# A change to a kernel

A Trainium2 kernel in raw Bass. Each change is traced through the code before it is run; then its result is given, and at the end why.

## The inputs

From the reference program:

~~~python
D_MODEL = 1024
BATCH = 1
SEQ = 256
DEPTH = 2
D_FF = 2816
NORM_EPS = 1e-6
LRU_WIDTH = 512
LRU_HEADS = 8
LRU_HEAD_DIM = LRU_WIDTH // LRU_HEADS
LRU_CONV_WIDTH = 4
LRU_C = 8.0
MLA_HEADS = 8
QK_NOPE_DIM = 64
QK_ROPE_DIM = 32
V_HEAD_DIM = 64
Q_LORA_RANK = 384
KV_LORA_RANK = 256
ROPE_THETA = 10000.0
Q_BLOCK = 128
CONV_CH = 512
CONV_WIDTH = 31
N_BRANCH = 3
IN_A = 2 * LRU_WIDTH
IN_B = Q_LORA_RANK + KV_LORA_RANK + QK_ROPE_DIM
IN_C = 2 * CONV_CH
IN_G = N_BRANCH * D_MODEL
D_IN = IN_A + IN_B + IN_C + IN_G
MAX_POS_OFFSET = 4096
N_HEADS = 16
HEAD_DIM = 64
ATTN_WIDTH = N_HEADS * HEAD_DIM
DILATED_PATTERNS = ((128, 1), (512, 4), (2048, 16))
N_GROUPS = len(DILATED_PATTERNS)
FOX_Q_BLOCK = 128
ROT_DIM = HEAD_DIM // 4
ROPE_THETA_2 = 500000.0
D_FF_2 = -(-8 * D_MODEL // (3 * 256)) * 256
RMS_EPS = 1e-6
NEG_INF = -1e30
N_MIXERS = 2
N_A_LAYERS = (DEPTH + 1) // 2
N_B_LAYERS = DEPTH // 2
_drawn_inputs = setup_inputs
def setup_inputs(seed=0):
    out = dict(first_inputs(seed))
    for name, value in second_inputs(seed + 1).items():
        if name != "x":
            out[name + "_2"] = value
    return out
def setup_inputs(seed=0):
    import zlib
    import numpy as np
    out = dict(_drawn_inputs(seed))
    spreads = {}
    factors = {'ffn1_norm': 3.658,
     'mix_norm': 2.968,
     'lru_b_gate': 8.0,
     'q_norm': 8.0,
     'kv_norm': 8.0,
     'conv_ln_g': 3.847,
     'conv_ln_b': 3.898,
     'ffn2_norm': 4.258,
     'a_norm_2': 6.989,
     'b_norm_2': 6.551,
     'ffn_norm_2': 2.667,
     'final_norm_2': 2.667}
    for name, (base, spread) in spreads.items():
        noise = np.random.default_rng([zlib.crc32(name.encode()), seed]).standard_normal(out[name].shape)
        drawn = base * np.exp(spread * noise) if base else spread * noise
        out[name] = __import__('jax').numpy.asarray(drawn.astype(out[name].dtype))
    for name, factor in factors.items():
        out[name] = (out[name] * factor).astype(out[name].dtype)
    return out
~~~

## The kernel

This version passes the check below. Parts that the changes do not touch are left out, as marked.

~~~python
from contextlib import ExitStack
import numpy as np
import concourse.bass as bass
from concourse import mybir
F32, F32R, BF16, I32 = mybir.dt.float32, mybir.dt.float32r, mybir.dt.bfloat16, mybir.dt.int32
ACT, ALU = mybir.ActivationFunctionType, mybir.AluOpType
AX = mybir.AxisListType.X
P = 128
S, D, DEPTH = 256, 1024, 2
RB = S // P
KT = D // P
FF = 2816
UNITS = FF // 256
W = 512
# ... lines 15 to 18 left out
HD, NH, GROUPS, ROT = 64, 16, 3, 16
# ... lines 20 to 29 left out
PAIRS = NH // 2
CHUNKS_OF_PAIR = [(t, g) for t in "qkv" for g in range(GROUPS)]
# ... lines 32 to 35 left out
def dil_run(u, kinds):
    at = [n for n, c in enumerate(dil_chunks(u)) if c[1] in kinds]
# ... lines 38 to 54 left out
FOX_TURNS = (NORM_TURNS + [(f"{qk}{n}", "act" if n % 2 == 0 else "dve") for qk in "qk" for n in range(8)]
             + [(f"o{n}", "split") for n in range(4)])
MIX_UNITS = [("glu", 2, "act"), ("val", 2, "act"), ("pa0", 2, "act"), ("pa1", 2, "act"), ("pb0", 2, "dve"), ("pb1", 1, "dve"),
             ("g00", 2, "dve"), ("uq0", 1, "act"), ("uq1", 1, "act"), ("uk", 1, "act"), ("uv", 0, "act"),
             ("g01", 2, "dve"), ("y00", 1, "dve"), ("y01", 1, "dve"),
             ("g10", 2, "dve"), ("g11", 2, "dve"), ("g20", 2, "dve"), ("g21", 2, "dve"),
# ... lines 61 to 67 stand in the diff
        self.names = [n for n, *_ in items]
        self.kind = {n: k for n, *_, k in items}
        self.items = items
    def place(self, name):
        return self.names.index(name)
    def upto(self, name, *kinds):
        return sum(self.kind[n] in kinds for n in self.names[:self.place(name) + 1])
# ... lines 75 to 78 left out
def turn_counts(turns):
    o = Order(turns)
    return {"turn": len(turns), "thi": o.total("split"), "tdve": o.total("split", "dve"), "tact": o.total("act")}
def unit_counts(units):
    o = Order(units)
    return {"unit": len(units), "udve": o.total("dve", "both"), "uact": o.total("act", "both"), "slot": sum(n for _, n, _ in units)}
COUNTS = {
    "ffn": {"slot": 3 * UNITS, **turn_counts(FFN_TURNS), "x": 4, "norm": 1, "ffn": 1, "gain": 1},
    "mix": {**unit_counts(MIX_UNITS), **turn_counts(MIX_TURNS), "x": 4, "norm": 1, "mix": 1, "gain": 1},
    "fin": {"x": 4, "norm": 1},
    "dil": {**unit_counts(DIL_UNITS), **turn_counts(DIL_TURNS), "x": 4, "norm": 1, "head": NH, "gain": 1},
    "fox": {**unit_counts(FOX_UNITS), **turn_counts(FOX_TURNS), "x": 4, "norm": 1, "head": NH, "gain": 1},
}
KEYS = ("slot", "turn", "thi", "tdve", "tact", "x", "norm", "gain", "ffn", "unit", "udve", "uact", "mix", "head")
LAYER = ("ffn", "mix", "ffn")
TAIL = ("dil", "ffn", "fox", "ffn", "fin")
class Base:
    def __init__(self, at, layer, first, final, ffn_scale):
        self.ffn_scale, self.layer = ffn_scale, layer
        self.first, self.final = first, final
        self.next, self.early = None, False
        self.by_residue = self.loads_final_gain = False
        self.slot, self.unit, self.udve, self.uact = at["slot"], at["unit"], at["udve"], at["uact"]
        self.turn, self.thi, self.tdve, self.tact = at["turn"], at["thi"], at["tdve"], at["tact"]
        self.x, self.norm, self.gain, self.ffn, self.mix, self.head = (at[k] for k in ("x", "norm", "gain", "ffn", "mix", "head"))
        self.ring, self.third = at["slot"] % 3, at["slot"] // 3
def bases():
    assert all(COUNTS[p].get("turn", 0) % 2 == 0 for p in COUNTS)
    at, phases = dict.fromkeys(KEYS, 0), []
    for n, p in enumerate(LAYER * DEPTH + TAIL):
        in_layers = n < len(LAYER) * DEPTH
        phases.append((p, Base(at, n // len(LAYER), first=in_layers and n % len(LAYER) == 0,
                               final=n >= len(LAYER) * DEPTH + len(TAIL) - 2, ffn_scale=0.5 if in_layers else 1.0)))
        at = {k: at[k] + COUNTS[p].get(k, 0) for k in KEYS}
    for (before, b), (p, after) in zip(phases, phases[1:]):
        after.by_residue = p == "dil"
# ... lines 115 to 134 left out
def program(nc, w_stream, gains, vecs, gate_w, chunks, b_f, fins, consts, x_in, positions, out):
    ctx = ExitStack()
    with ctx:
        def sb(name, shape, dt=F32):
            return ctx.enter_context(nc.sbuf_tensor(name, shape, dt))
        def sem(name):
            return ctx.enter_context(nc.semaphore(name))
# ... lines 142 to 158 left out
        psum = ctx.enter_context(nc.psum_tensor("psum", [P, 8, W], F32))
# ... lines 160 to 168 left out
        ss, rs, rs8, ss4, rs4 = sm(2), sm(2), sm(2), sm(4), sm(4)
        mhalf, lsc, lexp, lt = sm(8), sm(4), sm(4), sm(20)
        negmax, den, rden = sm(32), sm(32), sm(32)
        posf, bf_bc = sm(2), sm(NH)
# ... lines 173 to 215 left out
        x_q, x_k = region(0, RB, NH, HD + 2), region(2112, RB, NH, HD + 2)
# ... lines 217 to 221 left out
        x_lf = region(17664, 6, RB * NH)
        rscr = [region(o_junk + 256 * n, RB, MH, 16) for n in range(4)]
        loaded = [sem(f"loaded{r}") for r in range(3)]
        hi_done, lo_done, slot_used = sem("hi_done"), sem("lo_done"), sem("slot_used")
        turned, thi, tdve, tact = sem("turned"), sem("turn_hi"), sem("turn_dve"), sem("turn_act")
        x_done, ss_done, r_done = sem("x_done"), sem("ss_done"), sem("r_done")
        silu_done, h_row, ffn_out = sem("silu_done"), sem("h_row_done"), sem("ffn_out_in_psum")
        udve, uact = sem("unit_out_dve"), sem("unit_out_act")
# ... lines 230 to 261 left out
        bank = lambda b: psum[:, b]
        pair = lambda u: psum[:, 2 * (u % 2):2 * (u % 2) + 2]
        tbank = lambda t: psum[:, 6 + t % 2]
# ... lines 265 to 268 left out
            return (b.ring + i) % 3
        def third(b, i):
            return b.third + (b.ring + i) // 3
        def product_in(eng, b, units, name):
            eng.wait_ge(slot_used, b.slot + units.slots_upto(name))
        def unit_products(eng, b, j):
            eng.wait_ge(slot_used, b.slot + (2 if isinstance(j, int) and j == 0 else j * 3 + 1))
        def gate_up(b, j):
            if isinstance(j, int) and j == 0:
                return pair(1 if b.final else 0)
            return psum[:, 4:6]
# ... lines 280 to 285 stand in the diff
            return psum[:, 4 + t // 2, (t % 2) * S:(t % 2 + 1) * S]
        def lru_gate(t):
            return psum[:, 6 + t // 2, (t % 2) * S:(t % 2 + 1) * S]
        def place(groups, bank0, h, rb):
            n = groups * (rb + 1) * P
            if groups == 1:
                return psum[:, bank0 + h % 2, rb * P:rb * P + n]
            if rb == 0:
                return psum[:, {4: 4, 6: 5}[bank0], 0:n]
            first_bank = {4: 2, 6: 6}[bank0]
            return psum[:, first_bank:first_bank + 2].rearrange("p a b -> p (a b)")[:, 0:n]
# ... lines 297 to 303 left out
        def scores(groups, h, rb):
            return place(groups, 4, h, rb)
        def turned_p(groups, h, rb):
            return place(groups, 6, h, rb)
        def buffers(groups):
            return 2 if groups == 1 else 1
        def output_lag(groups):
            return 4 if groups == 1 else 2
        def o_banks(groups, round_):
            return psum[:, 2 - 2 * (round_ % 2):4 - 2 * (round_ % 2)] if groups == 1 else psum[:, 0:2]
        def by_token(b, ap):
            return ap.rearrange("p (m c) -> p c m", c=4) if b.by_residue else ap
        def in_order(b, ap):
            return ap.rearrange("p (c m) -> p c m", c=4) if b.by_residue else ap
        def dil_tiles(u, group):
            pair_, t, g = dil_chunks(u)[group[0]]
            first = "qk".index(t) * GROUPS + g
            return d_T[pair_ % 3][:, first:first + len(group)], [dil_chunks(u)[n][1] for n in group]
# ... lines 322 to 326 left out
        def dil_turned_out(first):
            return psum[:, dil_bank(first), 0:P].rearrange("p (c m) -> p c m", c=2)
# ... lines 329 to 333 left out
        def _(sp):
# ... lines 335 to 347 left out
            sp.dma_start(bf_bc, b_f.partition_broadcast(P)).then_inc(rest_in, 16)
            sp.dma_start(gain_f[:], gains[sum("gain" in COUNTS[p] for p, _ in phases)]).then_inc(rest_in, 16)
            def load(b, i, more=0):
                sp.wait_ge(lo_done, b.slot + more + (i + 1))
                src = w_stream[bass.ds(b.slot + more + (i + 3), 1)].rearrange("a p n -> (a p) n")
                sp.dma_start(raw[:, ring(b, i)], src).then_inc(loaded[ring(b, i)], 16)
            def next_gain(b):
                sp.wait_ge(tdve, b.tdve + 4)
                src = gains[bass.ds(b.gain + 1, 1)].rearrange("a p n -> (a p) n")
                sp.dma_start(gain[:], src).then_inc(gain_in, 16)
            def ffn(b):
                for i in range(8):
                    load(b, i)
                if not b.final:
# ... lines 362 to 367 left out
                if b.loads_final_gain:
                    sp.wait_ge(x_done, b.x + 4)
                    sp.dma_start(gfin, fins[1 if b.final else 0].partition_broadcast(P)).then_inc(fin_in, 16)
# ... lines 371 to 400 left out
        def _(act):
            def split(b, i, more=0, thirds=0):
                r = ring(b, i + 2)
                act.wait_ge(loaded[r], (third(b, i + 2) + thirds - (ring(b, i + 2) == 0)) * 16 + 16)
                if not (i == 0 and isinstance(more, int)):
                    act.wait_ge(slot_used, b.slot + more + i)
# ... lines 407 to 447 left out
            def attention(b, heads, h0, groups, p_rows, p_cols, tail=lambda h: None):
                lag = buffers(groups)
                def turned_out(h):
# ... lines 451 to 453 left out
                    if groups == 1:
                        act.activation(p_cols[h % 2], psum[:, 6 + h % 2, 0:3 * P], ACT.Copy).then_inc(pt_act, 1)
# ... lines 456 to 469 left out
            def unit_wait(b, plan, name):
                product_in(act, b, plan, name)
            def ffn(b):
# ... lines 473 to 483 left out
                def silu(j):
                    unit_products(act, b, j)
                    for rb in range(RB):
                        act.activation(f_sg[:, rb], gate_up(b, j)[:, rb, 0:256], ACT.Silu, scale=rs[:, rb:rb + 1]).then_inc(silu_done, 1)
# ... lines 488 to 492 left out
                def unit(j, ahead=3):
                    split(b, -1, more=j * 3, thirds=j)
                    h_hi(j - 1)
                    split(b, 0, more=j * 3, thirds=j)
                    silu(j)
                    if ahead == 3:
                        split(b, 1, more=j * 3, thirds=j)
# ... lines 500 to 520 left out
            def mix(b):
                plan, units, M = Order(MIX_TURNS), Order(MIX_UNITS), b.mix
                done = [0]
                def upto(i):
                    while done[0] <= i:
                        split(b, done[0])
                        done[0] += 1
# ... lines 528 to 535 left out
                def rows(name, dst, scale):
                    if name == "uk":
                        act.wait_ge(uk_in, M + 1)
                    else:
                        unit_wait(b, units, name)
# ... lines 541 to 575 left out
                def turned_out(p):
                    for h in (2 * p, 2 * p + 1):
# ... lines 578 to 580 left out
                        act.activation(ptm[h % 2], psum[:, 6 + h % 2, 0:3 * P], ACT.Copy).then_inc(mla_pt, 1)
                def o_hi(p):
                    act.wait_ge(mla_pv, M * MPAIRS + p + 1)
                    act.activation(latT[:, 0, p], psum[:, 6, 0:S], ACT.Copy).then_inc(mla_hi, 1)
# ... lines 585 to 701 left out
            def dil(b):
# ... lines 703 to 710 left out
                def rows(u):
                    c0, c1 = (n * P for n in dil_run(u, "qk"))
                    unit_wait(b, units, f"u{u}")
# ... lines 714 to 746 left out
                for k in range(2 * NDIL):
                    u, half = divmod(k, 2)
# ... lines 749 to 780 left out
            def fox(b):
                plan = Order(FOX_TURNS)
                units = Order(FOX_UNITS)
                done = [0]
                def upto(i):
                    while done[0] <= i:
                        split(b, done[0])
                        done[0] += 1
# ... lines 789 to 795 left out
                act.activation(x_lf[:, 1], x_lf[:, 0], ACT.Exp, scale=-1.0).then_inc(fox_act, 1)
                upto(2)
                def heads_out(t, dst, half):
                    for n in range(4 * half, 4 * half + 4, 2):
# ... lines 800 to 802 left out
                for t, row, dst, scale in (("q", x_q, x_qT, rs8), ("k", x_k, x_kT, rs)):
                    for n in range(2):
                        u = units.place(f"{t}{n}")
                        unit_wait(b, units, f"{t}{n}")
                        for rb in range(RB):
                            ins = act.activation(row[:, rb, 8 * n:8 * n + 8, 0:HD], pair(u)[:, rb].rearrange("p (h d) -> p h d", d=HD),
                                                 ACT.Copy, scale=scale[:, rb:rb + 1])
                        ins.then_inc(uact, 1)
                        if t == "q" and n == 0:
                            act.wait_ge(fox_pe, 1)
# ... lines 813 to 821 stand in the diff
                upto(13)
                for n in range(2, 4):
                    hi_turns(b, plan, f"o{n}", xTh[:, 2 * n:2 * n + 2])
                upto(COUNTS["fox"]["slot"] - 2)
                next_norm(b)
                upto(COUNTS["fox"]["slot"] - 1)
            def fin(b):
# ... lines 829 to 835 left out
                def out_left(rb):
                    act.wait_ge(r_done, b.norm + rb + 1)
                    act.wait_ge(xg_done, 4 + 2 * rb + 2)
                    act.activation(x[:, rb, 0:W], d_x[:, rb, 0:W], ACT.Copy, scale=rs[:, rb:rb + 1]).then_inc(out_act, 1)
# ... lines 840 to 851 left out
        def _(dve):
            TS, TT, STT = dve.tensor_scalar, dve.tensor_tensor, dve.scalar_tensor_tensor
            def split(b, i, more=0):
                r = ring(b, i + 2)
                dve.wait_ge(hi_done, b.slot + more + (i + 3))
# ... lines 857 to 865 left out
            def norm_lo(b, half):
                for n in (2 * half, 2 * half + 1):
                    dve.wait_ge(thi, b.thi + (n + 1))
                    for i in range(2):
                        t = 2 * n + i
                        ins = STT(in_order(b, xTl[:, t]), by_token(b, tbank(n)[:, i * S:(i + 1) * S]), gain[:, t:t + 1],
                                  in_order(b, xTh[:, t].bitcast(F32)), ALU.mult, ALU.subtract)
                    ins.then_inc(tdve, 1)
            def lo_turns(b, plan, name, lo, hi, gains_=None, at_=None):
# ... lines 875 to 877 left out
                if gains_ is None:
                    TT(lo, src[:, 0:tiles * S].rearrange("p (t s) -> p t s", s=S), hi.bitcast(F32), ALU.subtract).then_inc(tdve, 1)
                else:
                    for i in range(tiles):
                        ins = STT(lo[:, i], src[:, i * S:(i + 1) * S], gains_[i], hi[:, i].bitcast(F32), ALU.mult, ALU.subtract)
                    ins.then_inc(tdve, 1)
            def copy_turn(b, plan, name, dst, parts):
                dve.wait_ge(turned, b.turn + (plan.place(name) + 1))
                dve.tensor_copy(dst, tbank(plan.place(name))[0:parts].rearrange("p (t s) -> p t s", s=S)).then_inc(tdve, 1)
# ... lines 887 to 904 left out
            def residual(u0, scale, ready, quarters):
                for c, rb in quarters:
                    ready(c, rb)
                    xs = x[:, rb, c * W:(c + 1) * W]
                    STT(xs, pair(u0 + c)[:, rb], scale, xs, ALU.mult, ALU.add).then_inc(x_done, 1)
# ... lines 910 to 951 left out
            def unit_wait(b, plan, name):
                product_in(dve, b, plan, name)
            def ffn(b):
# ... lines 955 to 971 left out
                def h_lo(j):
                    for rb in range(RB):
                        dve.wait_ge(thi, b.thi + j * 2 + (5 + rb))
                        rows = slice(rb * P, (rb + 1) * P)
                        TT(h_of(b, j, 1)[:, :, rows], psum[:, 6 + rb, 0:256].rearrange("p (t s) -> p t s", s=P),
                           h_of(b, j, 0)[:, :, rows].bitcast(F32), ALU.subtract).then_inc(tdve, 1)
                def unit(j, ahead=3):
                    split(b, -1, more=j * 3)
                    h_lo(j - 1)
                    split(b, 0, more=j * 3)
                    h_rows(j)
                    if ahead == 3:
                        split(b, 1, more=j * 3)
# ... lines 985 to 991 left out
                def ready(c, rb):
                    if c == 1 and rb == 1:
                        dve.wait_ge(slot_used, b.slot + 3 * UNITS)
# ... lines 995 to 1019 left out
            def mix(b):
                plan, units, M = Order(MIX_TURNS), Order(MIX_UNITS), b.mix
                done = [0]
                def upto(i):
                    while done[0] <= i:
                        split(b, done[0])
                        done[0] += 1
# ... lines 1027 to 1046 left out
                def biased(name, c, dst):
                    u, n = units.place(name), CHUNKS[c][1]
                    unit_wait(b, units, name)
# ... lines 1050 to 1053 left out
                    ins.then_inc(udve, 1)
# ... lines 1055 to 1061 left out
                def merge(n):
                    name, c = f"y{n // 2}{n % 2}", n % 2
                    unit_wait(b, units, name)
                    dve.wait_ge(g_sig, M * 6 + (n + 1))
                    cols, g, y = slice(c * W, (c + 1) * W), g_row[:, G_BUFFER[n]], pair(units.place(name))
                    if n < 2:
                        TT(merged[:, :, cols], y, g, ALU.mult).then_inc(udve, 1)
# ... lines 1069 to 1071 left out
                    TT(g, y, g, ALU.mult).then_inc(udve, 1)
                    dve.drain()
                    TT(merged[:, :, cols], merged[:, :, cols], g, ALU.add).then_inc(merged_done if n >= 4 else merged_two, 1)
# ... lines 1075 to 1098 left out
                def o_lo(p):
                    dve.wait_ge(mla_hi, M * MPAIRS + p + 1)
                    TT(latT[:, 1, p], psum[:, 6, 0:S], latT[:, 0, p].bitcast(F32), ALU.subtract).then_inc(mla_lo, 1)
                dve.wait_ge(vec_in, M * 16 + 16)
                lam = vec_("lam", 0, 4)
                STT(lt[:, 0:4], lam, -1.0, lam, ALU.mult, ALU.max).then_inc(lam_dve, 1)
# ... lines 1105 to 1118 left out
                for n in range(2):
# ... lines 1120 to 1124 left out
                    ins.then_inc(tdve, 1)
# ... lines 1126 to 1208 left out
                TT(cacc, cacc, over(psum[:, 4, 0:S], 4), ALU.subtract).then_inc(cent_done, 1)
                upto(26)
                dve.wait_ge(var_in, M + 1)
                TS(crs[:, 0], psum[:, 5, 0:S], EPS, None, ALU.add).then_inc(vare_done, 1)
# ... lines 1213 to 1235 left out
                ready = lambda c, rb: dve.wait_ge(slot_used, b.slot + 35 + c)
# ... lines 1237 to 1240 left out
            def dil(b):
                plan, units = Order(DIL_TURNS), Order(DIL_UNITS)
                norm_lo(b, 1)
                def v_out(u):
# ... lines 1245 to 1254 left out
                    ins.then_inc(udve, 1)
                def tiles_out(u, n):
# ... lines 1257 to 1265 left out
                    if len(set(kinds)) == 1:
                        TS(dst, src, HD ** -0.5 if kinds[0] == "q" else 1.0, None, ALU.mult).then_inc(tdve, 1)
                    else:
                        TS(dst[:, 0], src[:, 0], HD ** -0.5, None, ALU.mult)
                        dve.tensor_copy(dst[:, 1], src[:, 1]).then_inc(tdve, 1)
# ... lines 1271 to 1290 left out
                dve.tensor_copy(rs_res, psum[:, 4, 0:RB]).then_inc(rs_moved, 1)
                dve.drain()
                for k in range(2, 2 * NDIL):
                    u, half = divmod(k, 2)
# ... lines 1295 to 1306 left out
                    if half and u:
# ... lines 1308 to 1326 left out
                def ready(c, rb):
                    dve.wait_ge(slot_used, b.slot + k + 3 + c)
                def normed_residual(c):
                    for rb in range(RB):
                        ready(c, rb)
                        cols = slice(c * W, (c + 1) * W)
                        STT(x[:, rb, cols], d_x[:, rb, cols], rs_f[:, rb:rb + 1], pair(units.place("wo0") + c)[:, rb],
                            ALU.mult, ALU.add).then_inc(x_done, 1)
# ... lines 1335 to 1338 left out
            def fox(b):
                plan, units = Order(FOX_TURNS), Order(FOX_UNITS)
                done = [0]
                def upto(i):
                    while done[0] <= i:
                        split(b, done[0])
                        done[0] += 1
                if not b.early:
                    norm_lo(b, 0)
# ... lines 1348 to 1357 stand in the diff
                dve.wait_ge(fox_act, 1)
                TS(x_lf[:, 2], x_lf[:, 2], 0.0, None, ALU.min)
                log1p(x_lf[:, 3], x_lf[:, 1], x_lf[:, 4], x_lf[:, 5], x_lf[:, 0], (-1.0, x_lf[:, 2])).then_inc(fox_dve, 1)
                for idx, (t, dst) in enumerate((("q", x_qT), ("q", x_qT), ("k", x_kT), ("k", x_kT))):
                    half = idx % 2
                    upto(2 * idx + 3)
                    for n in range(4 * half + 1, 4 * half + 4, 2):
                        copy_turn(b, plan, f"{t}{n}", dst[0:HD + 2, 2 * n:2 * n + 2], HD + 2)
                def v_out(n):
                    unit_wait(b, units, f"v{n}")
                    for rb in range(RB):
                        ins = TS(x_v[:, rb, n * W:(n + 1) * W], pair(units.place(f"v{n}"))[:, rb], rs[:, rb:rb + 1], None, ALU.mult)
                    ins.then_inc(udve, 1)
# ... lines 1371 to 1373 left out
                def more(h):
                    if h == 1:
                        v_out(1)
                    if h == NH:
                        for n in range(2):
                            lo_turns(b, plan, f"o{n}", xTl[:, 2 * n:2 * n + 2], xTh[:, 2 * n:2 * n + 2], at_=4 + n)
                attention(b, NH, 0, 1, x_pt, x_o, more=more)
# ... lines 1381 to 1383 left out
                def ready(c, rb):
                    dve.wait_ge(slot_used, b.slot + last + c)
# ... lines 1386 to 1390 left out
            def fin(b):
                for rb in range(RB):
                    dve.wait_ge(r_done, b.norm + rb + 1)
                    dve.drain()
                    TS(x[:, rb, W:], d_x[:, rb, W:], rs[:, rb:rb + 1], None, ALU.mult).then_inc(out_dve, 1)
# ... lines 1396 to 1401 left out
        def _(pool):
            TS, TT = pool.tensor_scalar, pool.tensor_tensor
# ... lines 1404 to 1406 left out
            def rms(b):
# ... lines 1408 to 1412 left out
                TS(rs8, rs, HD ** -0.5, None, ALU.mult).then_inc(r_done, 1)
            def double_rms(b):
# ... lines 1415 to 1429 left out
                TT(rs, rs, rs_f, ALU.mult).then_inc(r_done, 1)
# ... lines 1431 to 1438 left out
            def mix(b):
# ... lines 1440 to 1459 left out
                def with_conv_bias(c):
# ... lines 1461 to 1467 left out
                    TT(merged[:, :, cols], merged[:, :, cols], bias_g, ALU.add).then_inc(bias_merged, 1)
                    pool.drain()
                wait(tdve, b.tdve + plan.upto("val1", "split", "dve"))
# ... lines 1471 to 1511 left out
            def fox(b):
                wait(x_done, b.x + 4)
                pool.memset(x_q[:, :, :, HD:HD + 1], 1.0)
                pool.memset(x_k[:, :, :, HD + 1:HD + 2], 1.0).then_inc(fox_ones, 1)
# ... lines 1516 to 1550 left out
            TS(ang[:, 1], ang[:, 1], -1.0, np.pi / 2, ALU.mult, ALU.add).then_inc(trig_pool, 1)
# ... lines 1552 to 1571 left out
        def _(pe):
            def use(b, i, kts, cols, hi, lo, ready, dst, start, stop, more=0, order=None, done=None):
                r = ring(b, i)
                first = isinstance(i, int) and isinstance(more, int) and b.slot + more + i == 0
                if not first:
                    pe.wait_ge(lo_done, b.slot + more + (i + 1))
                for n, (kt, at_) in enumerate(kts):
                    if first and n < 3:
                        pe.wait_ge(piece_lo, n + 1)
                    elif first:
                        pe.wait_ge(lo_done, 1)
                    ready(kt)
                    for rb in range(RB):
                        rows = slice(rb * P, (rb + 1) * P)
                        for k, (s, w) in enumerate(((hi, whi), (hi, wlo), (lo, whi))):
                            ins = pe.matmul(dst(rb), s(kt)[:, rows], w[:, r, at_:at_ + cols],
                                            start=start and n == 0 and k == 0, stop=stop and n == len(kts) - 1 and k == 2)
                return ins
            def norm_turn(b, n):
                pe.wait_ge(x_done, b.x + (2 if n < 2 else 4))
                if n >= 2 or b.early:
                    pe.wait_ge(tdve, b.tdve + (n - 1))
# ... lines 1594 to 1601 left out
            def x_ready(b):
                def ready(kt):
                    if kt == 2:
                        norm_turn(b, 2)
                        norm_turn(b, 3)
                    if kt % 2 == 0:
                        pe.wait_ge(tdve, b.tdve + (kt // 2 + 1))
                return ready
            xh, xl = (lambda kt: xTh[:, kt]), (lambda kt: xTl[:, kt])
            never = lambda kt: None
            def ffn(b):
                if not b.early:
                    norm_turns(b)
                def up(i, half, ready=never, more=0, j=1):
                    ins = use(b, i, [(4 * half + k, k * W) for k in range(4)], W, xh, xl, ready, lambda rb: gate_up(b, j)[:, rb],
                              half == 0, half == 1, more=more)
                    ins.then_inc(slot_used, 1)
                def down_block(i, j, c, rb, more=0, start=False, stop=False):
                    pe.wait_ge(tdve, b.tdve + j * 2 + 6)
                    pe.wait_ge(lo_done, b.slot + more + (i + 1))
# ... lines 1622 to 1628 left out
                def down(i, j, more=0, first=False):
# ... lines 1630 to 1632 left out
                    ins.then_inc(slot_used, 1)
                def turn_h(j):
                    for rb in range(RB):
                        pe.wait_ge(tdve, b.tdve + j * 2 + (3 + rb))
# ... lines 1637 to 1639 left out
                def unit(j, first=False):
                    if not first:
                        pe.wait_ge(h_row, b.ffn * UNITS + j)
                    up(-1, 0, more=j * 3)
                    if first:
                        pe.wait_ge(h_row, b.ffn * UNITS + j)
                    turn_h(j - 1)
                    up(0, 1, more=j * 3)
                    down(1, j - 1, more=j * 3, first=first)
                def last_units():
# ... lines 1650 to 1655 left out
                    if not b.next:
# ... lines 1657 to 1663 left out
                        down_block(before, j - 1, 1, 1).then_inc(slot_used, 1)
                        down_block(last, j, 0, 1, stop=True).then_inc(ffn_out, 1)
                        down_block(last, j, 1, 1, stop=True).then_inc(slot_used, 1)
# ... lines 1667 to 1674 left out
                    down_block(before, j - 1, 1, 1).then_inc(slot_used, 1)
                    norm_turns(b.next)
                    down_block(last, j, 1, 0, stop=True).then_inc(ffn_out, 1)
                    down_block(last, j, 1, 1, stop=True).then_inc(slot_used, 1)
# ... lines 1679 to 1684 left out
            def turn(b, plan, name, parts, at_=None):
                t = plan.place(name)
                dst = tbank(t) if at_ is None else bank(at_)
                if t >= 2:
# ... lines 1689 to 1691 left out
                    else:
                        pe.wait_ge(tdve, b.tdve + plan.upto(before, "split", "dve"))
# ... lines 1694 to 1696 left out
            def turns_left(b, plan, name):
                pe.wait_ge(tact, b.tact + plan.upto(name, "act"))
                pe.wait_ge(tdve, b.tdve + plan.upto(name, "split", "dve"))
            def units_left(b, units, name):
                pe.wait_ge(uact, b.uact + units.upto(name, "act"))
                pe.wait_ge(udve, b.udve + units.upto(name, "dve"))
            def unit_free(b, units, name):
                u = units.place(name)
                if u >= 2:
# ... lines 1706 to 1708 left out
                    elif units.kind[before] == "dve":
                        pe.wait_ge(udve, b.udve + units.upto(before, "dve"))
            def whole(b, units, name, i, slots, cols, hi, lo, ready, k_per_slot=4, between=None, col0=0):
                unit_free(b, units, name)
                u = units.place(name)
                for s in range(slots):
                    kts = [(s * k_per_slot + k, k * cols) for k in range(k_per_slot)]
                    ins = use(b, i + s, kts, cols, hi, lo, ready, lambda rb: pair(u)[:, rb, 0:cols], s == 0, s == slots - 1)
                    ins.then_inc(slot_used, 1)
                    if s == 0 and between:
                        between()
            def attention(b, heads, h0, groups, p_rows, p_cols, q_of, k_of, masks, v_of, before_pv=lambda: None):
# ... lines 1721 to 1747 left out
                def pv(h, rb):
                    round_ = (h - h0) // 8
# ... lines 1750 to 1762 left out
                def first_scores():
# ... lines 1764 to 1785 left out
            def mix(b):
# ... lines 1787 to 1789 left out
                x_in_place = x_ready(b)
# ... lines 1791 to 1890 left out
                def latents_out(kt):
                    if kt in (0, 2):
                        pe.wait_ge(tdve, b.tdve + plan.upto(f"lat{kt // 2}", "split", "dve"))
                whole(b, units, "uq0", 13, 1, QR, lath, latl, latents_out, k_per_slot=3)
                whole(b, units, "uq1", 14, 1, QR, lath, latl, never, k_per_slot=3)
                pe.wait_ge(tdve, b.tdve + plan.upto("lat3", "split", "dve"))
# ... lines 1897 to 1919 left out
                def out(c, kt):
                    if kt % 2 == 0 and c == 0:
                        pe.wait_ge(tdve, b.tdve + plan.upto(f"m{kt // 2}", "split", "dve"))
# ... lines 1923 to 1926 left out
                    if kt % 4 == 3:
                        ins.then_inc(slot_used, 1)
# ... lines 1929 to 1942 left out
            def dil(b):
# ... lines 1944 to 1955 left out
                def scores_of(first):
                    pair_, blk = dil_item(first)[0] // 2, dil_item(first)[1]
                    if first % 4 == 0:
                        u = dil_unit_of(pair_, "k", GROUPS - 1)
                        for n in range(len(dil_groups(u))):
                            if n == 0:
                                pe.wait_ge(tact, b.tact + plan.upto(f"t{u}.0", "act"))
                            else:
                                pe.wait_ge(tdve, b.tdve + plan.upto(f"t{u}.1", "dve", "split"))
                        if len(dil_groups(u)) == 1:
                            pe.wait_ge(tdve, b.tdve + plan.upto(f"t{u}.0", "dve", "split"))
# ... lines 1967 to 1983 left out
                def pv(first):
                    pair_, blk = dil_item(first)[0] // 2, dil_item(first)[1]
                    if first % 4 == 0:
                        pe.wait_ge(udve, b.udve + units.upto(f"u{dil_unit_of(pair_, 'v', GROUPS - 1)}", "both"))
# ... lines 1988 to 2005 left out
                for u in range(NDIL):
                    if u >= 2:
                        pe.wait_ge(uact, b.uact + units.upto(f"u{u - 2}", "act", "both"))
                        pe.wait_ge(udve, b.udve + units.upto(f"u{u - 2}", "both"))
                    for half in range(2):
                        i = 2 * u + half
                        for n in range(4):
                            kt = 4 * half + n
                            ins = step(i, n, xh, xl, kt, lambda rb: pair(u)[:, rb], kt == 0, kt == 7, ready=never if u else first_ready)
                            if n == 3:
                                ins.then_inc(slot_used, 1)
# ... lines 2017 to 2021 left out
                            if n == 1:
                                if half and u:
# ... lines 2024 to 2033 left out
                pe.wait_ge(udve, b.udve + units.upto(f"u{u - 1}", "both"))
                def out(c, kt):
                    pe.wait_ge(item_out, 2 * kt + 2)
                    return step(i + 2 * (kt // 4) + c, kt % 4, oh, ol, kt, lambda rb: pair(u + c)[:, rb], kt == 0, kt == 7)
# ... lines 2038 to 2041 left out
                out(0, 3).then_inc(slot_used, 1)
# ... lines 2043 to 2049 left out
                out(1, 3).then_inc(slot_used, 1)
# ... lines 2051 to 2057 left out
                out(0, 7).then_inc(slot_used, 1)
                out(1, 4)
                out(1, 5)
                norm_turns(b.next)
                out(1, 6)
                out(1, 7).then_inc(slot_used, 1)
            def fox(b):
                plan, units = Order(FOX_TURNS), Order(FOX_UNITS)
# ... lines 2066 to 2072 stand in the diff
                    pe.matmul(psum[:, 4, 0:NH], con_("upper"), lf[:, 0], start=True, stop=True)
                    pe.matmul(psum[:, 4, NH:2 * NH], con_("upper"), lf[:, 1], start=True, stop=False)
                    pe.matmul(psum[:, 4, NH:2 * NH], ones[:], lf[:, 0], start=False, stop=True).then_inc(fox_pe, 1)
                def turns(t, src, half):
                    def go():
                        pe.wait_ge(uact, b.uact + units.upto(f"{t}{half}", "act"))
                        if t == "q" and half == 0:
                            pe.wait_ge(fox_act, 2)
                            pe.wait_ge(fox_ones, 1)
                        for n in range(4 * half, 4 * half + 4):
                            turn(b, plan, f"{t}{n}", [(i * S + rb * P, src[:, rb, 2 * n + i]) for i in range(2) for rb in range(RB)])
                    return go
# ... lines 2085 to 2095 stand in the diff
                                            for i in range(2) for rb in range(RB)], at_)
                def first_o(h):
                    if h >= NH and h < NH + 2:
                        pe.wait_ge(o_done, o_base + 1)
                        o_turn(h - NH, at_=4 + h - NH)
                o_base = o_count[0]
                run(first=2, tail=first_o)
                def out(c, k):
                    u = units.place(f"wo{c}")
                    def ready(kt):
                        if kt % 2 == 0:
                            pe.wait_ge(tdve, b.tdve + plan.upto(f"o{kt // 2}", "split", "dve"))
                        if c == 1 and kt == 6:
                            norm_turns(b.next)
                    ins = use(b, 13 + 2 * k + c, [(4 * k + n, n * W) for n in range(4)], W, xh, xl, ready, lambda rb: pair(u)[:, rb], k == 0, k == 1)
                    ins.then_inc(slot_used, 1)
# ... lines 2112 to 2126 left out
def weight_slots(a):
    def unit(w, c0, c1, per=4):
        n = w.shape[0] // P
        for k in range(0, n, per):
            yield tiles_of(w, range(k, min(k + per, n)), c0, c1)
    def ffn(w1, w2):
        def up(j):
            gu = np.concatenate([w1[:, 256 * j:256 * (j + 1)], w1[:, FF + 256 * j:FF + 256 * (j + 1)]], axis=1)
            yield from unit(gu, 0, W)
        def down(j):
            yield tiles_of(w2, (2 * j, 2 * j + 1), 0, D)
        yield from up(0)
        for j in range(1, UNITS):
            yield from up(j)
            yield from down(j - 1)
        yield from down(UNITS - 1)
    def mix(n):
# ... lines 2144 to 2146 left out
        yield from unit(w, pc0 + W, pc0 + 2 * W)
        yield from unit(w, pc0, pc0 + W)
        yield from unit(w, 0, W)
        yield from unit(w, W, 2 * W)
        yield from unit(w, pb0, pb0 + W)
        yield from unit(w, pb0 + W, pc0, per=KT)
        def gate(n):
            yield from unit(w, pg0 + n * W, pg0 + (n + 1) * W)
        def branch(out_w):
            for c in range(2):
                yield from unit(a[out_w][n], c * W, (c + 1) * W)
        yield from gate(0)
        for c in range(2):
            yield from unit(a["w_uq"][n], QR * c, QR * (c + 1), per=3)
        ukv = a["w_ukv"][n].reshape(KVR, MH, NOPE + VD)
        ukv = np.concatenate([ukv[:, :, :NOPE].reshape(KVR, -1), ukv[:, :, NOPE:].reshape(KVR, -1)], axis=1)
        yield from unit(ukv, 0, D, per=2)
        yield from gate(1)
        yield from branch("lru_w_out")
        for g in range(2, 6):
            yield from gate(g)
        yield from branch("mla_w_o")
        yield from branch("conv_w_out")
        for k in range(2):
            for c in range(2):
                yield tiles_of(a["w_out"][n], range(4 * k, 4 * k + 4), c * W, (c + 1) * W)
    for n in range(DEPTH):
        yield from ffn(a["ffn1_w1"][n], a["ffn1_w2"][n])
        yield from mix(n)
        yield from ffn(a["ffn2_w1"][n], a["ffn2_w2"][n])
    w = a["a_w_in_2"][0].reshape(D, GROUPS, 3, PAIRS, P)
    for u in range(NDIL):
        yield from unit(np.concatenate([w[:, g, "qkv".index(t), pair_] for pair_, t, g in dil_chunks(u)], axis=1), 0, W)
    w = a["a_w_out_2"][0]
    for k in range(2):
        for c in range(2):
# ... lines 2183 to 2190 stand in the diff
        for c in range(2):
            yield tiles_of(w, range(4 * k, 4 * k + 4), c * W, (c + 1) * W)
    yield from ffn(a["ffn_w_gu_2"][1], a["ffn_w_down_2"][1])
def shape_constants():
    i = np.arange(P)
    con = np.zeros((P, NCON), np.float32)
# ... lines 2197 to 2273 left out
~~~

## The check

Each version is built for the chip and then run in the instruction-level simulator with its race detector on. The run must end, and the outputs must be finite and agree with the reference within bounds. A version can fail by a data race, a semaphore race, a deadlock, NaN or inf, wrong values, a read of memory that it has not written, or a refusal by the build. The simulator fills memory that was never written with NaN and refuses most reads of bytes that still belong to an earlier tile.

## Change 1, to the kernel above

~~~diff
--- before.py
+++ after.py
@@ -61,7 +61,7 @@
              ("y10", 1, "dve"), ("y11", 1, "dve"), ("y20", 1, "dve"), ("y21", 1, "dve"),
              ("wo0", 2, "x"), ("wo1", 2, "x")]
 DIL_UNITS = [(f"u{n}", 2, "both" if dil_run(n, "v") else "act") for n in range(NDIL)] + [("wo0", 2, "x"), ("wo1", 2, "x")]
-FOX_UNITS = ([("f", 1, "dve")] + [(f"{t}{n}", 2, "dve" if t == "v" else "act") for t in "qkv" for n in range(2)]
+FOX_UNITS = ([("q0", 3, "act")] + [(f"{t}{n}", 2, "dve" if t == "v" else "act") for t in "qkv" for n in range(2)][1:]
              + [("wo0", 2, "x"), ("wo1", 2, "x")])
 class Order:
     def __init__(self, items):
@@ -280,6 +280,8 @@
         def h_of(b, j, part):
             t0 = 2 if isinstance(j, int) and j == UNITS - 1 else 0
             return braT[:, part, t0:t0 + 2]
+        def fox_f(rb):
+            return psum[:, 4 + rb, 0:NH]
         def mla_scores(h, rb):
             return psum[:, 6 + h % 2, rb * P:rb * P + (rb + 1) * P]
         def conv_acc(t):
@@ -813,9 +815,9 @@
                             c = psum[:, 4, 0:RB * NH].rearrange("p (r h) -> p r h", r=RB)
                             act.activation(x_q[:, :, :, HD + 1], c, ACT.Copy)
                             act.activation(x_k[:, :, :, HD], c, ACT.Copy, scale=-1.0).then_inc(fox_act, 1)
-                        upto(2 * u + 1)
+                        upto(2 * u + 3)
                         heads_out(t, dst, n)
-                        upto(2 * u + 2)
+                        upto(2 * u + 4)
                 upto(12)
                 first_o = lambda n: hi_turns(b, plan, f"o{n}", xTh[:, 2 * n:2 * n + 2], at_=4 + n)
                 attention(b, NH, 0, 1, x_p, x_pt, tail=lambda h: first_o(h - (NH - 2)))
@@ -1348,10 +1350,9 @@
                 norm_lo(b, 1)
                 upto(0)
                 dve.wait_ge(r_done, b.norm + 1)
-                unit_wait(b, units, "f")
+                dve.wait_ge(slot_used, b.slot + 2)
                 for rb in range(RB):
-                    ins = STT(x_lf[:, 2, rb * NH:(rb + 1) * NH], pair(0)[:, rb, 0:NH], rs[:, rb:rb + 1], bf_bc, ALU.mult, ALU.add)
-                ins.then_inc(udve, 1)
+                    STT(x_lf[:, 2, rb * NH:(rb + 1) * NH], fox_f(rb), rs[:, rb:rb + 1], bf_bc, ALU.mult, ALU.add)
                 dve.drain()
                 STT(x_lf[:, 0], x_lf[:, 2], -1.0, x_lf[:, 2], ALU.mult, ALU.max).then_inc(fox_dve, 1)
                 upto(1)
@@ -2066,7 +2067,14 @@
                 o_count[0] = 0
                 if not b.early:
                     norm_turns(b)
-                whole(b, units, "f", 0, 1, NH, xh, xl, x_ready(b), k_per_slot=KT)
+                x_in_place = x_ready(b)
+                q0 = pair(units.place("q0"))
+                def q0_half(i, half):
+                    use(b, i, [(4 * half + k, k * W) for k in range(4)], W, xh, xl, x_in_place, lambda rb: q0[:, rb],
+                        half == 0, half == 1).then_inc(slot_used, 1)
+                q0_half(0, 0)
+                use(b, 1, [(k, k * NH) for k in range(KT)], NH, xh, xl, x_in_place, fox_f, True, True).then_inc(slot_used, 1)
+                q0_half(2, 1)
                 def sums():
                     pe.wait_ge(fox_dve, 2)
                     lf = x_lf[:, 3].rearrange("p (r h) -> p r h", r=RB)
@@ -2085,11 +2093,10 @@
                 first_scores, run = attention(b, NH, 0, 1, x_p, x_pt, lambda h, g: x_qT[0:HD + 2, h], lambda h, g: x_kT[0:HD + 2, h],
                                               (maskb[:, P:2 * P], maskb[:, 0:2 * P]), lambda h, g, kb: x_v[:, kb, h * HD:(h + 1) * HD],
                                               before_pv=lambda: units_left(b, units, "v1"))
-                todo = [None, turns("q", x_q, 0), turns("q", x_q, 1), turns("k", x_k, 0), turns("k", x_k, 1), first_scores]
-                for n, name in enumerate(("q0", "q1", "k0", "k1", "v0", "v1")):
-                    whole(b, units, name, 1 + 2 * n, 2, W, xh, xl, never, between=todo[n])
-                    if n == 0:
-                        sums()
+                todo = [turns("q", x_q, 0), turns("q", x_q, 1), turns("k", x_k, 0), turns("k", x_k, 1), first_scores]
+                sums()
+                for n, name in enumerate(("q1", "k0", "k1", "v0", "v1")):
+                    whole(b, units, name, 3 + 2 * n, 2, W, xh, xl, never, between=todo[n])
                 turns_left(b, plan, "k7")
                 def o_turn(n, at_=None):
                     turn(b, plan, f"o{n}", [(i * S + rb * P, x_o[:, rb, (2 * n + i) * P:(2 * n + i + 1) * P])
@@ -2183,8 +2190,11 @@
             yield tiles_of(w, range(4 * k, 4 * k + 4), c * W, (c + 1) * W)
     yield from ffn(a["ffn_w_gu_2"][0], a["ffn_w_down_2"][0])
     w = a["b_w_in_2"][0]
+    first, second = unit(w, 0, W)
+    yield first
     yield from unit(w, 3 * NH * HD, 3 * NH * HD + NH, per=KT)
-    for c in range(6):
+    yield second
+    for c in range(1, 6):
         yield from unit(w, c * W, (c + 1) * W)
     w = a["b_w_out_2"][0]
     for k in range(2):
~~~

### Trace

1. The diff, in order.
   - FOX_UNITS: `("f", 1, "dve")` goes and `("q0", 3, "act")` leads. Every later fox unit moves down one place.
   - `fox_f(rb)`: a new PSUM view, bank 4+rb, columns 0 to 15.
   - ACT: `upto(2 * u + 1)` and `upto(2 * u + 2)` become +3 and +4.
   - DVE: the wait on "f" becomes `slot_used >= b.slot + 2`. The read moves from `pair(0)` to `fox_f`, and the `udve` increment is removed.
   - PE: `whole("f")` is replaced by `q0_half(0,0)`, an f product in slot 1, then `q0_half(2,1)`. All three take the same `x_in_place`.
   - PE: the todo list loses its `None`, and `sums()` comes before the loop over q1 to v1, whose slots start at `3 + 2 * n`.
   - `weight_slots`: yields q0's first half, f, q0's second half, then c = 1 to 5.

2. Slot counts. Before: 1 + 6·2 + 2·2 = 17. After: 3 + 5·2 + 4 = 17. `unit(w, 0, W)` has n = 8 and per = 4, so it yields exactly two items and the unpacking holds. The stream order q0a, f, q0b matches indices 0, 1, 2. The loop uses 3+2n: q1 at 3, v1 at 11 and 12, then wo from 13, matching `13 + 2 * k + c`. The stream is consistent.

3. Counters. `slots_upto("q0")` is 3, so ACT's wait for q0 asks for b.slot+3, reached by `q0_half(2,1)`. For q1 it is 5. The `udve` total falls from 3 to 2 in COUNTS, and one increment is removed, so the later bases agree. `unit_free` for k0 (place 2) looks back to q0, kind act. These counts close.

4. ACT's splits. u was 1 for q0, giving `upto(3)`; u is now 0, giving `upto(0 + 3)` = 3. For k1, u was 4, giving 9 then 10; u is now 3, giving 9 then 10. ACT's order is unchanged.

5. Does DVE's new wait hang? `upto(0)` prepares slot 2 before the wait. PE needs lo_done b.slot+1 and b.slot+2 for indices 0 and 1, which precede that split. The f product's increment is the second one, so b.slot+2 is met without q0's second half. No cycle appears here.

6. Banks 4 and 5 for f. Who writes `fox_f` before the DVE read? The matmul in slot 1 runs kt 0 to 7 with start and stop True and increments on its last matmul, so the read is ordered and covered. `sums()` later writes bank 4 after `fox_dve >= 2`, whose increments follow the f reads on DVE. q0 accumulates in banks 0 and 1, so the f start flag in banks 4 and 5 does not touch its written-bits; the Trainium skill's PSUM page limits that clearing to the written bank and quadrants. This access closes.

7. The shared `x_in_place`. Its body is `if kt == 2: norm_turn(b, 2); norm_turn(b, 3)`, then for even kt a wait on `b.tdve + (kt // 2 + 1)`. It holds no state. How often does PE reach kt == 2?
   - `q0_half(0, 0)`: kts 0, 1, 2, 3. kt 2 runs norm turns 2 and 3.
   - the f `use`: `[(k, k * NH) for k in range(KT)]`, kts 0 to 7. kt 2 runs norm turns 2 and 3 again.
   - `q0_half(2, 1)`: kts 4 to 7, none.

   In the old code only f took `x_ready`, so the turns ran once. Now PE issues each twice.

8. Does anything order the second norm turn 2 behind the readers of the first? Its waits are `x_done >= b.x + 4`, already met, and `tdve >= b.tdve + 1` for n = 2, also met. Between the two calls PE waits only for tdve+2 (kt 2 in q0_half), lo_done b.slot+2, and tdve+1 at kt 0 of f. The first wait that covers the evacuation of turn 2 is tdve+3 at kt 4, which stands after the repeat. Turn n goes to `tbank(n)`, that is bank 6 for n = 2 and bank 7 for n = 3. DVE's `norm_lo(b, 1)` reads `tbank(2)` after `thi`, with no wait that holds PE's second write back. The body of `norm_turn` (1594 to 1601) is left out, but the turn that `norm_lo` consumes has to be written there. So PE's second write of bank 6 and the read of bank 6 are unordered. The same holds for bank 7: the second turn 3 waits only for tdve+2. The skill's PSUM page makes such overlap on one bank and quadrant a collision.

9. Counting `turned`. If each turn increments it, as `b.turn + (plan.place(name) + 1)` implies, two extra increments make later waits such as `copy_turn` pass two turns early, so banks 6 and 7 would be read before the real transposes finish. That yields more unordered accesses, not a hang, since every wait is a lower bound.

10. PSUM parity after the shift. wo0 was place 7, `pair(7)` = banks 2 and 3; it is now place 6, banks 0 and 1, and wo1 takes banks 2 and 3. The final ffn still has `pair(1 if b.final else 0)`, banks 2 and 3, for its first product. Formerly those held wo0, whose residual is covered by the x_done+2 wait of the early norm turns. Now they hold wo1, whose residual that wait does not cover. In the non-final ffns, pair 0 matches mix's wo0 at place 22. DVE's order of the wo1 residual against the next norm_lo is in lines 1386 to 1390, left out, so this is a second likely race, not a settled one.

11. wo0 against attention. `o_banks(1, 1)` is banks 0 and 1, the last round's output, and wo0 now starts there, with a printed wait on o0's turn only. Other waits may stand in the left-out lines (2112 onward), so this stays open.

12. Weighing. Slot stream, counters and the f read hold. The repeated norm turns are issued on every schedule, and no wait separates the second write of banks 6 and 7 from ACT's and DVE's reads of the first. The race detector should report that early in fox, before any output comparison. The parity shift adds a second hazard of the same kind. The forecast is a data race.

Verdict before the run: it fails with a data race (chance of passing: 3 in 100).

### Result

The version failed with a data race.

~~~text
PsumBankConflict: PSUM bank conflict (core 0): PE WRITE(psum) and the earlier Activation READ(psum) both use PSUM bank 6, partitions 0-31, and nothing orders them: the earlier instruction is Activation instruction #970 and engine PE is only synchronized with Activation instructions through #966.
Prior Instruction I-2363 : ACT Activation out=[dt.float32r@xTh_set+1280:[[2048, 128], [1, 256]]] in=[dt.float32@psum_set+3328:[[4096, 128], [1, 256]], 0, dt.float32@gain_set+5:[[8, 128], [1, 1]], 0] func=ActivationFunctionType.Copy  update:S[turn_hi]++1
Current Instruction I-11887 :  PE Matmult wait:S[turn_dve]>=173 out=[dt.float32@psum_set+3072:[[4096, 128], [1, 128]]] in=[dt.float32@con_set:[[1584, 128], [1, 128]], dt.float32@x_set+512:[[2048, 128], [1, 128]]] start_tensor_calc=True stop_tensor_calc=True is_transpose=True tile_size=(128, 128) tile_position=(0, 0) 
~~~

## Trying a fix

Steps 7 and 8 found it: PE's write at 3072 is norm turn 2 repeated into bank 6, while ACT #970 reads 3328 with gain 5. Product f must issue no turns, yet wait for tiles 4 to 7. Steps 10 and 11 need wo0's old parity restored.

~~~diff
--- before.py
+++ after.py
@@ -62,5 +62,5 @@
              ("wo0", 2, "x"), ("wo1", 2, "x")]
 DIL_UNITS = [(f"u{n}", 2, "both" if dil_run(n, "v") else "act") for n in range(NDIL)] + [("wo0", 2, "x"), ("wo1", 2, "x")]
-FOX_UNITS = ([("q0", 3, "act")] + [(f"{t}{n}", 2, "dve" if t == "v" else "act") for t in "qkv" for n in range(2)][1:]
+FOX_UNITS = ([("q0", 3, "act")] + [(f"{t}{n}", 2, "dve" if t == "v" else "act") for t in "qkv" for n in range(2)][1:] + [("gap", 0, "x")]
              + [("wo0", 2, "x"), ("wo1", 2, "x")])
 class Order:
@@ -2074,5 +2074,6 @@
                         half == 0, half == 1).then_inc(slot_used, 1)
                 q0_half(0, 0)
-                use(b, 1, [(k, k * NH) for k in range(KT)], NH, xh, xl, x_in_place, fox_f, True, True).then_inc(slot_used, 1)
+                f_in_place = lambda kt: x_in_place(kt) if kt >= 4 else None
+                use(b, 1, [(k, k * NH) for k in range(KT)], NH, xh, xl, f_in_place, fox_f, True, True).then_inc(slot_used, 1)
                 q0_half(2, 1)
                 def sums():
~~~

Each norm turn is now issued once, and f still waits for tdve+3 and tdve+4. The zero-slot "gap" puts wo0 back at place 7, banks 2 and 3, and wo1 at 8, with slot and increment totals unchanged. v1 now shares banks 2 and 3 with the first output round; `units_left` should cover it. Left-out residual lines, likely using `units.place`, and banks 4 and 5 after the preceding ffn remain the risk. Chance of passing: 80 in 100.

The patched version passed the check.

The check passed, and by the code norm turns 2 and 3 are issued once; the patched version was not run on a chip. The `f_in_place` line cures the fault and keeps the early `f` product. "Steps 10 and 11 need wo0's old parity restored" is stronger than shown: both rested on left-out lines, and no run tested the `"gap"` hunk alone. It adds only a place in `FOX_UNITS` that no product uses.

## Why change 1 failed

A PE write and another engine's read of the same bank and quadrant must be ordered, even where they touch different columns, as the two in the message do, or a collision can return wrong data. The Trainium skill's PSUM page gives this rule, so a chip is exposed too. Before the change, `f` was the sole fox product given `x_ready(b)`; q0 and the later projections took `never`, so one pass over kt issued each turn once.

The trace in hindsight. Step 7 decided it, with step 8: kt 2 is reached twice, and the repeat has no covering wait. The message settles bank 6 and ACT's read; the run does not show the DVE read of step 8 or the conflict on bank 7. Steps 10 and 11 rested partly on left-out lines, and step 12 states as a fact the second hazard that step 10 had left unsettled. The patched version returns wo0 to `pair(1)` and wo1 to `pair(0)`, which answers both doubts, though no run shows either as a race. Step 9's extra `turned` counts were inferred from the wait in `copy_turn`, because part of `norm_turn` is left out.

To carry over. When a readiness callback also issues work at a given index, count how often each new caller reaches that index, and check that a repeat waits for the readers of the first result.
